# A change to a kernel

A Trainium2 kernel in raw Bass. Each change is traced through the code before it is run; then its result is given, and at the end why.

## The inputs

From the reference program:

~~~python
D_MODEL = 1024
BATCH = 1
SEQ = 512
DEPTH = 2
RMS_EPS = 1e-6
ROPE_THETA = 500000.0
HEAD_DIM = 64
ROPE_DIMS = HEAD_DIM // 4
Q_BLOCK = 128
NEG_INF = -1e30
MLSTM_HEADS = 4
MLSTM_HEAD_DIM = D_MODEL // 2 // MLSTM_HEADS
MLSTM_W = MLSTM_HEADS * MLSTM_HEAD_DIM
MLSTM_CHUNK = 64
CONV_WIDTH = 4
DIFF_HEADS = 4
DIFF_HEAD_DIM = D_MODEL // 2 // DIFF_HEADS // 2
DIFF_W = DIFF_HEADS * 2 * DIFF_HEAD_DIM
NSA_HEADS = D_MODEL // HEAD_DIM
NSA_KV_HEADS = 4
NSA_HEAD_DIM = HEAD_DIM
NSA_Q_W = NSA_HEADS * NSA_HEAD_DIM
NSA_KV_W = NSA_KV_HEADS * NSA_HEAD_DIM
CMP_BLOCK = 32
CMP_STRIDE = 16
CMP_HIDDEN = 256
SEL_BLOCK = 64
N_SEL = 6
N_LOCAL = 2
WINDOW = 256
NSA_Q_BLOCK = 32
FORCE_SCORE = 1e4
FFN_HIDDEN = -(-8 * D_MODEL // (3 * 256)) * 256
EVEN_SPLITS = (2 * MLSTM_W, MLSTM_W, MLSTM_W, MLSTM_HEADS, MLSTM_HEADS, DIFF_W, DIFF_W, DIFF_W)
ODD_SPLITS = (NSA_Q_W,) + (NSA_KV_W,) * 6 + (3 * NSA_HEADS,)
kernel_name = "hybrid_mlstm_diffattn_nsa_swiglu"
~~~

The reference program's inputs, by name, type and shape:

~~~text
x: float32 [1, 512, 1024]
l0_mix_norm: float32 [1024]
l0_w_in: float32 [1024, 3592]
l0_conv_w: float32 [4, 1024]
l0_b_igate: float32 [4]
l0_b_fgate: float32 [4]
l0_mlstm_norm: float32 [4, 128]
l0_lam_q1: float32 [64]
l0_lam_k1: float32 [64]
l0_lam_q2: float32 [64]
l0_lam_k2: float32 [64]
l0_diff_norm: float32 [4, 128]
l0_w_out: float32 [1024, 1024]
l0_ffn_norm: float32 [1024]
l0_w_gate: float32 [1024, 2816]
l0_w_up: float32 [1024, 2816]
l0_w_down: float32 [2816, 1024]
l1_mix_norm: float32 [1024]
l1_w_in: float32 [1024, 2608]
l1_cmp_pos_k: float32 [32, 64]
l1_cmp_w1_k: float32 [2048, 256]
l1_cmp_w2_k: float32 [256, 64]
l1_cmp_pos_v: float32 [32, 64]
l1_cmp_w1_v: float32 [2048, 256]
l1_cmp_w2_v: float32 [256, 64]
l1_b_gate: float32 [16, 3]
l1_w_out: float32 [1024, 1024]
l1_ffn_norm: float32 [1024]
l1_w_gate: float32 [1024, 2816]
l1_w_up: float32 [1024, 2816]
l1_w_down: float32 [2816, 1024]
final_norm: float32 [1024]
~~~

## The kernel

This version passes the check below. Parts that the changes do not touch are left out, as marked.

~~~python
from contextlib import ExitStack
import concourse.bass as bass
from concourse import mybir
ALU = mybir.AluOpType
ACT = mybir.ActivationFunctionType
AX = mybir.AxisListType
F32 = mybir.dt.float32
F32R = mybir.dt.float32r
P = 128
D = 1024
T = 512
KT = D // P
TT = T // P
FFN = 2816
HT = FFN // P
HALF = HT // 2
EPS = 1e-6
BIG = 1e30
GROUPS, HEADS, HD = 4, 16, 64
NSEL = 6
NCMP, CPAD = 31, 32
CHUNKS = 16
CCOLS = GROUPS * NCMP
LAM_INIT = 0.2
UNIT = HALF * P
RAW, SPL = 4, 2
ABANKS = 4
C_CONV, C_MLN, C_DFN, C_POSK, C_POSV, PROWS = 40, 72, 76, 80, 96, 112
# ... lines 29 to 31 left out
def shape_constants():
# ... lines 33 to 45 left out
    col = np.arange(P)
# ... lines 47 to 69 left out
FIRST = {}
# ... lines 71 to 84 left out
TILES = ([("X", b) for b in range(8)] + [("PAR", 0)] + [("QK", m) for m in range(8)] + [("IF", 0)]
         + [("VM", i) for i in range(4)] + [("O", m) for m in range(4)] + [("QD", m) for m in range(4)]
         + [("KD", m) for m in range(4)] + [("VD", i) for i in range(4)]
         + [(kind, h) for h in range(4) for kind in ("MH", "DEN", "DO")] + [("HB", h) for h in range(8)]
         + [("WO0", m) for m in range(8)] + [("UP0", t) for t in range(2 * HT)] + [("DN0", m) for m in range(8)]
         + [("KC", 0), ("KC", 1), ("VC", 0), ("VC", 1), ("GT", 0), ("Q", 0), ("GTT", 0)]
         + [("Q", m) for m in range(1, 8)]
# ... lines 92 to 99 stand in the diff
def plan_banks():
    bank, used, nxt = {}, [0] * ABANKS, 0
    for kind, k in TILES:
        if kind in ("DN0", "DN1"):
            b, nxt = k % 2, 2
        elif kind in ("UP0", "UP1"):
# ... lines 106 to 108 left out
        bank[kind, k] = (b, used[b])
# ... lines 110 to 129 left out
def gain_at(n, m, it=0):
    c = GAIN[n] + m
    return slice(c, c + 1) if isinstance(it, int) else bass.ds(it * 2 + c, 1)
def tile_at(m, it=0, step=2):
    return slice(m * T, (m + 1) * T) if isinstance(it, int) else bass.ds(it * (step * T) + m * T, T)
def trunk(nc, A, consts, out):
    with ExitStack() as ctx:
        at = [(nc.sbuf_base + 31) // 32 * 32]
        def place(name, width, dt=F32, offset=None):
            o = at[0] if offset is None else offset
            if offset is None:
                at[0] += (4 * width + 31) // 32 * 32
            return nc.alloc_sbuf_tensor_at(name, [P, width], dt, offset=o)[:, :]
        sems = {}
        def S(name):
            if name not in sems:
                sems[name] = ctx.enter_context(nc.semaphore(name))
            return sems[name]
        kc = place("shape_constants", K_END)
        par = place("feature_params", PROWS)
        hT = place("residual", KT * T)
        y_at = at[0]
# ... lines 152 to 155 left out
        wh = [place(f"w_high{s}", UNIT, F32R) for s in range(SPL)]
        wl = [place(f"w_low{s}", UNIT, F32R) for s in range(SPL)]
        tmp = [place(f"work{s}", 516) for s in range(4)]
        rcol = place("rcol", 4)
        msq = place("msq", 4)
# ... lines 161 to 179 left out
        neghalf = place("neg_half", 32)
        arena = at[0]
        assert arena + 4 * 2 * HT * T <= nc.sbuf_usable_end, (arena + 4 * 2 * HT * T, nc.sbuf_usable_end)
        def row(name, first, rows, dt=F32):
            return place(name, rows * T, dt, arena + 4 * first * T)
# ... lines 185 to 201 left out
        Gh = row("ffn_high", 0, HT, F32R)
        Gl = row("ffn_low", HT, HT, F32R)
        qraw = row("q_raw", 0, 8)
        gpre = row("gate_pre", 7, 1)[0:48, :]
        selm = row("sel_mask", 0, 4)
        tk = row("topk_work", 4, 2)
        qrot = row("q_rot", 8, 8)
        ksd = row("k_sel_dup", 16, 4)
        kwd = row("k_win_dup", 20, 4)
        vsw = row("v_sel_win", 24, 4)
        oacc = row("o_rows", 28, 8)
        kvd = [row("k_cmp_dup", 28, 4), row("v_cmp_dup", 32, 4)]
        kph = row("cmp_in_high", 36, 4, F32R)
        kpl = row("cmp_in_low", 40, 4, F32R)
        sr = [row(f"score{s}", 36 + s if s < 3 else 6, 1) for s in range(4)]
        eT = [row(f"probs_T{s}", 39 + s if s < 3 else 7, 1) for s in range(4)]
        vcb = row("vc_blocks", 42, 2)
# ... lines 219 to 230 stand in the diff
            return A[name].rearrange("(k p) n -> p k n", p=P)
        w_in0, w_in1 = rows("l0_w_in"), rows("l1_w_in")
        w_out = [rows("l0_w_out"), rows("l1_w_out")]
        w_gate = [rows("l0_w_gate"), rows("l1_w_gate")]
        w_up = [rows("l0_w_up"), rows("l1_w_up")]
        w_down = [rows("l0_w_down"), rows("l1_w_down")]
        w1 = {"C1K": rows("l1_cmp_w1_k"), "C1V": rows("l1_cmp_w1_v")}
        def ps(tile):
            return abank[BANK[tile][0]]
        def col(m, n=P):
            return slice(m * n, (m + 1) * n)
        def tcol(m):
            return slice(m * T, (m + 1) * T)
        def bank_free(tile):
            return S(f"bank_free{BANK[tile][0]}")
        def wait_bank(eng, tile, it=0, per=0):
            n = BANK[tile][1]
            if n:
                eng.wait_ge(bank_free(tile), n + it * per)
        def wait_taken(eng, tile, it=0, per=0):
            eng.wait_ge(bank_free(tile), BANK[tile][1] + 1 + it * per)
        def wait_unit(eng, u, it=0, per=0):
            eng.wait_ge(S("unit_done"), u + 1 + it * per)
        def width(u):
            return WIDTH.get(stage_of(u)[0], KT * P)
        def load(eng, u, view, src, it=0, per=0):
# ... lines 257 to 261 left out
        def split_high(act, u, it=0, per=0):
# ... lines 263 to 266 left out
            if u >= SPL:
                wait_unit(act, u - SPL, it, per)
# ... lines 269 to 271 left out
            act.activation(dst, src, ACT.Copy).then_inc(S("split_high"), 1)
        def split_low(dve, u, it=0, per=0):
# ... lines 274 to 284 left out
        def take_probs(eng, n):
# ... lines 286 to 290 left out
            if on_act(n):
                eng.activation(eT[n % 4][:, 0:w], aux[:, 2 + n % 2, 0:w], ACT.Copy).then_inc(S("probs_by_act"), 1)
            else:
                eng.tensor_copy(eT[n % 4][:, 0:w], aux[:, 2 + n % 2, 0:w]).then_inc(S("probs_by_dve"), 1)
# ... lines 295 to 298 left out
        def _(sp):
            sp.dma_start(kc[:, 0:256], consts[:, 0:256]).then_inc(S("ident_in"), 16)
            for i in range(TT):
                sp.dma_start(xnat[:, i * D:(i + 1) * D], A["x"][0, i * P:(i + 1) * P, :]).then_inc(S(f"x_in{i}"), 16)
# ... lines 303 to 307 left out
            sp.dma_start(prow[C_MLN:C_DFN, 0:P], A["l0_mlstm_norm"]).then_inc(S("params_in"), 16)
            sp.dma_start(prow[C_DFN:C_POSK, 0:P], A["l0_diff_norm"]).then_inc(S("params_in"), 16)
# ... lines 310 to 337 left out
            def load_ffn(layer):
                u0 = FIRST[f"UP{layer}"]
                with sp.Fori(0, HT // 2) as it:
                    for c in range(4):
                        w = (w_gate if c % 2 == 0 else w_up)[layer]
                        tile = raw[(u0 + c) % RAW][:, 0:KT * P].rearrange("p (k n) -> p k n", n=P)
                        load(sp, u0 + c, tile, w[:, :, bass.ds(it * 256 + (c // 2) * P, P)], it, 4)
                u0 = FIRST[f"DN{layer}"]
                with sp.Fori(0, 4) as it:
                    for c in range(4):
                        tile = raw[(u0 + c) % RAW].rearrange("p (k n) -> p k n", n=P)
                        load(sp, u0 + c, tile, w_down[layer][:, HALF * (c % 2):HALF * (c % 2 + 1),
                                                             bass.ds(it * 256 + (c // 2) * P, P)], it, 4)
            for u in range(RAW):
                load_unit(u)
            sp.dma_start(kc[:, 256:K_END], consts[:, 256:K_END]).then_inc(S("consts_in"), 16)
            for u in range(RAW, FIRST["UP0"]):
                load_unit(u)
            load_ffn(0)
            for u in range(FIRST["KC"], FIRST["UP1"]):
# ... lines 358 to 365 stand in the diff
        def _(pe):
            def mm3(o, ah, al, bh, bl, first, last):
                pe.matmul(o, ah, bh, start=first, stop=False)
                pe.matmul(o, ah, bl, start=False, stop=False)
                return pe.matmul(o, al, bh, start=False, stop=last)
            def unit_split(u, it=0, per=0):
                pe.wait_ge(S("split_low"), u + 1 + it * per)
            def feature_unit(u, tile, y_ready=None, it=0, per=0, uses=0):
                s = u % SPL
                unit_split(u, it, per)
                wait_bank(pe, tile, it, uses)
                for k in range(KT):
                    if y_ready:
                        pe.wait_ge(S(y_ready[0]), y_ready[1] + k)
                    mm = mm3(ps(tile)[:, :], wh[s][:, col(k)], wl[s][:, col(k)], yh[:, tcol(k)], yl[:, tcol(k)],
                             k == 0, k == KT - 1)
                mm.then_inc(S("unit_done"), 1)
            def token_unit(u, tiles, j):
# ... lines 384 to 393 left out
                mm.then_inc(S("unit_done"), 1)
            def narrow_unit(u, tile, n):
# ... lines 396 to 401 left out
                mm.then_inc(S("unit_done"), 1)
            def norm_columns(n):
                pe.wait_ge(S("sq_sum"), 9 * n)
                for i in range(TT):
                    mm = pe.matmul(aux[:, 0, 2 * i:2 * i + 2], tmp[0][:, col(i)], ones[:, 0:2], start=True, stop=True)
                mm.then_inc(S("norm_cols"), 1)
            def norm_rows(n):
                pe.wait_ge(S("norm_diag"), n + 1)
                pe.matmul(aux[:, 1, :], ones, tmp[3][:, 0:T], start=True, stop=True).then_inc(S("norm_rows"), 1)
            pe.wait_ge(S("ident_in"), 16)
            for b in range(8):
                i, half = b // 2, b % 2
# ... lines 414 to 535 left out
            for h in range(8):
                pe.wait_ge(S("head_diag"), h + 1)
                wait_bank(pe, ("HB", h))
                pe.matmul(ps(("HB", h))[:, :], ones, dg[h % 4], start=True, stop=True).then_inc(S("head_rows"), 1)
            def out_projection(layer):
                u0 = FIRST[f"WO{layer}"]
                for m in range(8):
                    if m == 0 and layer == 0:
                        feature_unit(u0, ("WO0", 0), ("mix_low", 1))
                    else:
                        if m == 0:
                            pe.wait_ge(S("mix_low"), 16)
                        feature_unit(u0 + m, (f"WO{layer}", m))
            def ffn(layer):
                n = 1 + 2 * layer
                u0, up = FIRST[f"UP{layer}"], f"UP{layer}"
                feature_unit(u0, (up, 0), ("y_low", 8 * n + 1))
                norm_columns(2 * layer + 1)
                feature_unit(u0 + 1, (up, 1))
                norm_rows(n)
                feature_unit(u0 + 2, (up, 2))
                feature_unit(u0 + 3, (up, 3))
                with pe.Fori(0, HT // 2 - 1) as it:
# ... lines 559 to 576 stand in the diff
            feature_unit(u, ("KC", 0), ("y_low", 17))
            norm_columns(2)
            feature_unit(u + 1, ("KC", 1))
            norm_rows(2)
            for m in range(2):
                feature_unit(FIRST["VC"] + m, ("VC", m))
            narrow_unit(FIRST["GT"], ("GT", 0), 48)
            for m in range(8):
                feature_unit(FIRST["Q"] + m, ("Q", m))
                if m == 0:
                    wait_taken(pe, ("GT", 0))
                    wait_bank(pe, ("GTT", 0))
                    for i in range(TT):
                        mm = pe.transpose(ps(("GTT", 0))[:, 48 * i:48 * i + 48], gpre[:, col(i)], ident[0:48, 0:48])
                    mm.then_inc(S("gates_turned"), 1)
            def hidden_unit(name, j):
# ... lines 593 to 605 left out
                mm.then_inc(S("unit_done"), 1)
# ... lines 607 to 670 left out
            def set_scores(n):
# ... lines 672 to 676 left out
                else:
                    pe.wait_ge(S("c_masked"), TT)
# ... lines 679 to 717 left out
            for q in range(8):
                i, half = TT - 1 - q // 2, q % 2
# ... lines 720 to 722 left out
                else:
                    wait_probs(pe, NSETS - 1)
                    wait_probs(pe, NSETS - 2)
                for m in range(4):
                    f = i * D + (4 * half + m) * P
                    mm = pe.transpose(aux[:, 2 + q % 2, col(m)], oacc[:, f:f + P], ident)
# ... lines 729 to 743 stand in the diff
                act.activation(yh[:, tile_at(m, it)], hT[:, tile_at(m, it)], ACT.Copy,
                               scale=par[:, gain_at(n, m, it)]).then_inc(S("y_high"), 1)
            def square(n, m, it=0):
                if 9 * (n - 1) + m:
                    act.wait_ge(S("sq_sum"), 9 * (n - 1) + m + it * 2)
                act.activation(tmp[1 + m % 2][:, 0:T], hT[:, tile_at(m, it)], ACT.Square).then_inc(S("sq"), 1)
            def norm_rows(n):
                act.wait_ge(S("norm_rows"), n + 1)
                act.activation(rinv, aux[:, 1, :], ACT.Copy).then_inc(S("rinv"), 1)
            def taken_scaled(dst, tile, i):
                act.activation(dst, ps(tile)[:, :], ACT.Copy, scale=rcol[:, i:i + 1]).then_inc(bank_free(tile), 1)
            for i in range(TT):
# ... lines 756 to 762 left out
                act.activation(hT.rearrange("p (m t) -> p m t", t=T)[:, 4:8, col(i)],
                               ps(("X", b))[:, :].rearrange("p (m t) -> p m t", t=P), ACT.Copy)\
                   .then_inc(bank_free(("X", b)), 1)
# ... lines 766 to 775 left out
            def post(u):
                name, j = stage_of(u)
                if name == "QK":
                    act.wait_ge(S("conv"), 4 * (j + 1))
                    act.activation(qk[:, tcol(j)], tmp[2 + j % 2][:, 0:T], ACT.Silu).then_inc(S("qk_done"), 1)
# ... lines 781 to 784 left out
                elif name == "VM" and j == 2:
# ... lines 786 to 788 left out
                    act.activation(grow[0:4, 0:T], grow[0:4, 0:T], ACT.Exp, scale=-1.0).then_inc(S("f_soft"), 1)
                    act.wait_ge(S("f_soft"), 2)
                    act.activation(grow[0:4, 0:T], grow[0:4, 0:T], ACT.Ln, bias=1.0).then_inc(S("f_soft"), 1)
                elif name == "O":
                    wait_taken(act, ("O", j))
                    act.activation(so[:, tcol(j)], so[:, tcol(j)], ACT.Sigmoid).then_inc(S("sig_o"), 1)
                    if j == 2:
                        act.wait_ge(S("u_col"), 1)
                        act.activation(emcol, aux[:, 0, 16:32], ACT.Exp).then_inc(S("exp_negm"), 1)
                        for h in range(3):
                            act.wait_ge(S("negM_rows"), h + 1)
                            act.activation(nmb[:, tcol(h)], aux[:, 1 + h, :], ACT.Copy).then_inc(S("negM_taken"), 1)
                elif name == "QD" and j == 2:
                    act.wait_ge(S("negM_rows"), 4)
                    act.activation(nmb[:, tcol(3)], aux[:, 0, :], ACT.Copy).then_inc(S("negM_taken"), 1)
# ... lines 804 to 823 left out
                elif name in ("KS", "KW"):
                    if u == FIRST["KS"]:
                        act.wait_ge(S("kc_product"), 1)
                        act.activation(kcd, ps(("KCD", 0))[:, 0:P], ACT.Copy).then_inc(bank_free(("KCD", 0)), 1)
# ... lines 828 to 833 left out
                elif name in ("C1K", "C1V") and j == 3:
# ... lines 835 to 837 left out
                    for hc in range(2):
                        product = ps((name, hc))[:, 0:CCOLS].rearrange("p (g n) -> p g n", n=NCMP)
                        if name == "C1K":
                            dst = hid[:, col(hc)].rearrange("p (g n) -> p g n", n=CPAD)[:, :, 0:NCMP]
                        else:
                            product = product.unsqueeze(2).to_broadcast([P, GROUPS, 4, NCMP])
                            dst = vhid[hc].rearrange("p (g h n) -> p g h n", h=4, n=CPAD)[:, :, :, 0:NCMP]
                        act.activation(dst, product, ACT.Silu).then_inc(bank_free((name, hc)), 1)
# ... lines 846 to 869 left out
            def cmp_take(i):
                act.wait_ge(S("c_turned"), i + 1)
                act.activation(cT[i], aux[:, 2, :], ACT.Copy).then_inc(S("c_probsT"), 1)
            def cmp_high(e):
# ... lines 874 to 877 left out
                act.activation(kph[:, c * CCOLS:(c + 1) * CCOLS].rearrange("p (g n) -> p g n", n=NCMP),
                               cmp_view(v, c), ACT.Identity,
                               bias=par[:, C_POSK + e:C_POSK + e + 1]).then_inc(S("cmp_high"), 1)
# ... lines 881 to 891 left out
            def down_post(layer, m, it=0):
# ... lines 893 to 897 left out
                else:
                    act.activation(hg[:, tile_at(m, it)], hT[:, tile_at(m, it)], ACT.Copy,
                                   scale=par[:, gain_at(n, m, it)]).then_inc(S("gained"), 1)
                square(n, m, it)
            def ffn(layer):
                u0, n = FIRST[f"UP{layer}"], 1 + 2 * layer
                for c in range(4):
                    split_high(act, u0 + SPL + c)
# ... lines 906 to 908 left out
                with act.Fori(0, HT // 2 - 2) as it:
                    for c in range(4):
                        split_high(act, u0 + SPL + 4 + c, it, 4)
                        ffn_post(layer, 2 + c // 2, c % 2, it)
                for c in range(4):
                    split_high(act, u0 + SPL + 2 * HT - 4 + c)
# ... lines 915 to 921 stand in the diff
                post(u)
            def decay_exp(n):
                act.wait_ge(S("m_log"), n + 1)
                act.activation(dbuf[n % 2][:, 0:T - n % 4 * P], dbuf[n % 2][:, 0:T - n % 4 * P], ACT.Exp)\
                   .then_inc(S("m_exp"), 1)
            decay_exp(0)
            for n in range(STEPS0):
                if 3 <= n < 19:
# ... lines 930 to 933 left out
                    act.activation(tmp[2 + m % 2][:, 0:(m % 4 + 1) * P], aux[:, 3, 0:(m % 4 + 1) * P], ACT.Copy)\
# ... lines 935 to 944 left out
                if n in LEAVES:
# ... lines 946 to 949 left out
                    act.activation(tmp[turn % 2][:, 0:T], num(k), ACT.Square).then_inc(S("head_sq"), 1)
                    if k < 4:
                        act.wait_ge(S("m_sum"), 4 * k + 4)
                        act.activation(dencol[:, 4 * k:4 * k + 4],
                                       ps(("DEN", k))[:, 0:8].rearrange("p (i w) -> p i w", w=2)[:, :, 0], ACT.Abs)\
                           .then_inc(bank_free(("DEN", k)), 1)
# ... lines 956 to 964 left out
            for h in range(8):
# ... lines 966 to 969 left out
                act.activation(yh[:, tcol(h)], num(h), ACT.Copy).then_inc(S("mix_high"), 1)
# ... lines 971 to 981 left out
            for n in range(0, NSETS + 4, 2):
# ... lines 983 to 993 left out
                for m in (n - 4, n - 3):
                    if m >= 0 and on_act(m):
                        if m == 0:
                            act.wait_ge(S("c_sum"), 2 * TT)
                        take_probs(act, m)
            for q in range(8):
                i, half = TT - 1 - q // 2, q % 2
                act.wait_ge(S("o_turned"), q + 1)
                act.activation(yh.rearrange("p (m t) -> p m t", t=T)[:, 4 * half:4 * half + 4, col(i)],
                               aux[:, 2 + q % 2, :].rearrange("p (m t) -> p m t", t=P), ACT.Copy)\
                   .then_inc(S("mix_high"), 1)
            for u in range(FIRST["WO1"], FIRST["UP1"]):
                if u < FIRST["UP1"] - 1:
# ... lines 1007 to 1018 stand in the diff
                dve.wait_ge(S("y_high"), 8 * n + m + 1 + it * 2)
                dve.scalar_tensor_tensor(out=yl[:, tile_at(m, it, 2)], in0=hT[:, tile_at(m, it, 2)],
                                         scalar=par[:, gain_at(n, m, it)],
                                         in1=yh[:, tile_at(m, it, 2)].bitcast(F32),
                                         op0=ALU.mult, op1=ALU.subtract).then_inc(S("y_low"), 1)
            def mean_square(n):
                if n == 0:
                    dve.wait_ge(S("x_sq"), TT)
                    src = ssx
                else:
                    dve.wait_ge(S("norm_cols"), n)
                    src = aux[:, 0, 0:8].rearrange("p (i w) -> p i w", w=2)[:, :, 0]
                dve.tensor_scalar(msq, src, 1.0 / D, EPS, ALU.mult, ALU.add).then_inc(S("msq"), 1)
            def norm_diag(n):
                dve.wait_ge(S("rcol"), n + 1)
                dve.tensor_tensor(tmp[3][:, 0:T].rearrange("p (i t) -> p i t", t=P),
                                  ident.unsqueeze(1).to_broadcast([P, TT, P]),
                                  rcol.unsqueeze(2).to_broadcast([P, TT, P]), ALU.mult).then_inc(S("norm_diag"), 1)
# ... lines 1037 to 1042 left out
            for b in range(0, 8, 2):
                i = b // 2
                dve.wait_ge(S("x_turned"), b + 1)
                dve.tensor_copy(hT.rearrange("p (m t) -> p m t", t=T)[:, 0:4, col(i)],
                                ps(("X", b))[:, :].rearrange("p (m t) -> p m t", t=P)).then_inc(bank_free(("X", b)), 1)
            dve.wait_ge(S("par_turned"), 1)
            dve.tensor_copy(par, ps(("PAR", 0))[:, 0:PROWS]).then_inc(bank_free(("PAR", 0)), 1)
# ... lines 1050 to 1070 left out
            def post(u):
                name, j = stage_of(u)
                if name == "QK":
# ... lines 1074 to 1076 left out
                    take(tmp[j % 2][:, 3:3 + T], ("QK", j)).then_inc(bank_free(("QK", j)), 1)
# ... lines 1078 to 1081 left out
                    dve.tensor_scalar(acc, tmp[j % 2][:, 3:3 + T], par[:, C_CONV + 24 + j:C_CONV + 25 + j], None,
                                      ALU.mult).then_inc(S("conv"), 1)
                    for k in (2, 1, 0):
                        dve.wait_ge(S("conv"), 4 * j + 3 - k)
                        dve.scalar_tensor_tensor(out=acc, in0=tmp[j % 2][:, k:k + T],
                                                 scalar=par[:, C_CONV + 8 * k + j:C_CONV + 8 * k + j + 1], in1=acc,
                                                 op0=ALU.mult, op1=ALU.add).then_inc(S("conv"), 1)
                elif name == "IF":
# ... lines 1090 to 1092 left out
                    dve.tensor_tensor(fpre, ps(("IF", 0))[32:36, :], rinv[32:36, :], ALU.mult)\
                       .then_inc(bank_free(("IF", 0)), 1)
                    wait_taken(dve, ("IF", 0))
                    dve.tensor_scalar(fpre, fpre, bif[0:4, 1:2], None, ALU.add).then_inc(S("f_pre"), 1)
# ... lines 1097 to 1114 left out
                elif name == "O":
                    wait_unit(dve, u)
                    take(so[:, tcol(j)], ("O", j)).then_inc(bank_free(("O", j)), 1)
                    if j == 2:
                        dve.wait_ge(S("gate_cols"), 1)
                        dve.tensor_copy(ucol, aux[:, 0, 0:16]).then_inc(S("u_col"), 1)
                elif name in ("QD", "KD", "KS", "KW"):
# ... lines 1122 to 1129 left out
                    take(tmp[r % 2][:, 0:T], (name, j)).then_inc(bank_free((name, j)), 1)
# ... lines 1131 to 1138 left out
                elif name == "Q":
                    wait_unit(dve, u)
                    r = 8 + j
                    take(qraw[:, tcol(j)], ("Q", j)).then_inc(bank_free(("Q", j)), 1)
# ... lines 1143 to 1145 left out
                    if j == 0:
                        dve.wait_ge(S("gates_turned"), 1)
                        dve.tensor_tensor(gates.rearrange("p (i n) -> p i n", n=48),
                                          ps(("GTT", 0))[:, 0:192].rearrange("p (i n) -> p i n", n=48),
                                          bgate.unsqueeze(1).to_broadcast([P, TT, 48]), ALU.add)\
                           .then_inc(bank_free(("GTT", 0)), 1)
                    for c in range(3 * j, min(3 * j + 3, CHUNKS)):
                        cmp_low(c)
                elif name in ("KC", "VC"):
# ... lines 1155 to 1166 left out
                    o.then_inc(bank_free((name, j)), 1)
                elif name == "GT":
                    wait_unit(dve, u)
                    take(gpre, ("GT", 0), hi=48).then_inc(bank_free(("GT", 0)), 1)
# ... lines 1171 to 1175 left out
                elif name in ("WO0", "WO1"):
                    wait_unit(dve, u)
                    dve.tensor_tensor(hT[:, tcol(j)], ps((name, j))[:, :], hT[:, tcol(j)], ALU.add)\
                       .then_inc(bank_free((name, j)), 1)
# ... lines 1180 to 1186 left out
            def token_take(u, dst):
                wait_unit(dve, u)
                name, _ = stage_of(u)
                for i in (1, 3):
                    dve.tensor_scalar(dst[:, tcol(i)], ps((name, i))[:, :], rcol[:, i:i + 1], None, ALU.mult)\
                       .then_inc(bank_free((name, i)), 1)
            def cmp_shift(i):
# ... lines 1194 to 1197 left out
                dve.tensor_tensor(tmp[i % 2][:, 0:T].rearrange("p (k a n) -> p a k n", a=2, n=CPAD),
                                  aux[:, 0:2, 0:256].rearrange("p a (k n) -> p a k n", n=CPAD),
                                  kc[:, K_CADD + i * CPAD:K_CADD + (i + 1) * CPAD].unsqueeze(1).unsqueeze(1)
                                  .to_broadcast([P, 2, 8, CPAD]), ALU.add).then_inc(S("c_masked"), 1)
# ... lines 1202 to 1206 left out
            def cmp_probs(i):
                x3 = tmp[i % 2][:, 0:T].rearrange("p (h n) -> p h n", n=CPAD)
                dve.wait_ge(S("c_exp"), i + 1)
                dve.tensor_reduce(rsum, x3, AX.X, ALU.add).then_inc(S("c_rsum"), 1)
                dve.wait_ge(S("c_rsum"), i + 1)
                dve.reciprocal(coef, rsum).then_inc(S("c_coef"), 1)
                if i == 0:
                    dve.tensor_tensor(x3, x3, kc[:, K_VIS:K_VIS + CPAD].unsqueeze(1).to_broadcast([P, 16, CPAD]),
                                      ALU.mult).then_inc(S("c_cut"), 1)
# ... lines 1216 to 1219 left out
            def cmp_low(e):
# ... lines 1221 to 1223 left out
                dve.scalar_tensor_tensor(out=kpl[:, k].rearrange("p (g n) -> p g n", n=NCMP), in0=cmp_view(v, c),
                                         scalar=par[:, C_POSK + e:C_POSK + e + 1],
                                         in1=kph[:, k].bitcast(F32).rearrange("p (g n) -> p g n", n=NCMP),
                                         op0=ALU.add, op1=ALU.subtract).then_inc(S("cmp_low"), 1)
            def gate_rows():
# ... lines 1229 to 1235 left out
                dve.tensor_tensor_scan(g[2], g[7], g[1], 0.0, ALU.mult, ALU.add).then_inc(s, 1)
                dve.wait_ge(s, 3)
                dve.scalar_tensor_tensor(out=g[3], in0=ipre, scalar=bif[0:4, 0:1], in1=g[2],
                                         op0=ALU.add, op1=ALU.subtract).then_inc(s, 1)
# ... lines 1240 to 1242 left out
                dve.scalar_tensor_tensor(out=g[5], in0=g[2], scalar=-1.0, in1=g[4],
                                         op0=ALU.mult, op1=ALU.subtract).then_inc(s, 1)
                dve.tensor_scalar(g[6], g[4], -1.0, None, ALU.mult).then_inc(s, 1)
            def ffn_post(layer, t, c, it=0):
# ... lines 1247 to 1249 left out
                if c == 0:
                    if t >= 2:
                        dve.wait_ge(S("ffn_prod"), n - 1 + it * 2)
                    take(tmp[2 * (t % 2)][:, 0:T], tile).then_inc(bank_free(tile), 1)
                    if t >= 1:
                        ffn_low(layer, t - 1, it)
                else:
                    take(tmp[2 * (t % 2) + 1][:, 0:T], tile).then_inc(bank_free(tile), 1)
            def ffn_low(layer, t, it=0):
                dve.wait_ge(S("ffn_high"), HT * layer + t + 1 + it * 2)
                dve.tensor_tensor(Gl[:, tile_at(t, it)], tmp[2 * (t % 2) + 1][:, 0:T],
                                  Gh[:, tile_at(t, it)].bitcast(F32), ALU.subtract).then_inc(S("ffn_low"), 1)
            def down_post(layer, m, it=0):
                wait_unit(dve, FIRST[f"DN{layer}"] + 2 * m + 1, it, 4)
                tile = (f"DN{layer}", m)
                dve.tensor_tensor(hT[:, tile_at(m, it, 2)], ps(tile)[:, :], hT[:, tile_at(m, it, 2)], ALU.add)\
                   .then_inc(bank_free(tile), 1)
                if layer == 0:
                    norm_low(2, m, it)
            def ffn(layer):
                u0, n = FIRST[f"UP{layer}"], 1 + 2 * layer
# ... lines 1271 to 1277 left out
                with dve.Fori(0, HT // 2 - 2) as it:
                    for c in range(4):
                        split_low(dve, u0 + SPL + 4 + c, it, 4)
                        ffn_post(layer, 2 + c // 2, c % 2, it)
                for c in range(4):
                    split_low(dve, u0 + SPL + 2 * HT - 4 + c)
                    ffn_post(layer, HT - 2 + c // 2, c % 2)
                ffn_low(layer, HT - 1)
                u0 = FIRST[f"DN{layer}"]
                with dve.Fori(0, 3) as it:
                    for c in range(4):
                        split_low(dve, u0 + SPL + c, it, 4)
                        if c % 2:
# ... lines 1291 to 1297 stand in the diff
                post(u)
            def take_squares(turn, k):
                dve.wait_ge(S("head_ss"), turn + 1)
                dve.tensor_scalar(hss[:, 4 * k:4 * k + 4],
                                  aux[:, 2, 0:8].rearrange("p (i w) -> p i w", w=2)[:, :, 0],
                                  1.0 / P, None if k < 4 else EPS, ALU.mult, ALU.bypass if k < 4 else ALU.add)\
                   .then_inc(S("head_ss_taken"), 1)
                if k < 4:
# ... lines 1306 to 1309 left out
                    dve.tensor_tensor(d, d, d, ALU.mult).then_inc(s, 1)
                    dve.wait_ge(s, 3 * k + 2)
                    dve.wait_ge(S("head_ss_taken"), turn + 1)
                    dve.scalar_tensor_tensor(out=hss[:, 4 * k:4 * k + 4], in0=d, scalar=EPS,
                                             in1=hss[:, 4 * k:4 * k + 4], op0=ALU.mult, op1=ALU.add).then_inc(s, 1)
            def decay_log(n):
# ... lines 1316 to 1320 left out
                dve.tensor_scalar(dbuf[n % 2][:, 0:T - j * P], nmb[:, h * T + j * P:(h + 1) * T],
                                  ucol[:, 4 * j + h:4 * j + h + 1], 0.0, ALU.add, ALU.min).then_inc(S("m_log"), 1)
# ... lines 1323 to 1341 left out
            def diff_mix(m):
# ... lines 1343 to 1350 left out
                dve.tensor_scalar(a, a, coef[:, c:c + 1], None, ALU.mult).then_inc(s, 1)
                dve.wait_ge(s, 3 * m + 3)
                dve.scalar_tensor_tensor(out=a, in0=b, scalar=coef[:, c + 1:c + 2], in1=a,
                                         op0=ALU.mult, op1=ALU.add).then_inc(S("d_mix"), 1)
            decay_log(0)
            for n in range(STEPS0):
                if n in LEAVES:
# ... lines 1358 to 1360 left out
                    dve.tensor_copy(num(k), ps(tile)[:, :]).then_inc(bank_free(tile), 1)
# ... lines 1362 to 1370 left out
            for h in range(9):
                if h < 8:
                    dve.wait_ge(S("head_rows"), h + 1)
                    dve.scalar_tensor_tensor(out=num(h), in0=num(h),
                                             scalar=par[:, C_MLN + h:C_MLN + h + 1], in1=ps(("HB", h))[:, :],
                                             op0=ALU.mult, op1=ALU.mult).then_inc(bank_free(("HB", h)), 1)
# ... lines 1377 to 1391 left out
            def select_step(k):
# ... lines 1393 to 1406 left out
                elif k == 1:
                    dve.tensor_reduce(imp, j4[:, :, 0:3], AX.X, ALU.add).then_inc(s, 1)
# ... lines 1409 to 1411 left out
                elif k == 3:
                    dve.scalar_tensor_tensor(out=i8, in0=ph.rearrange("p (g j r) -> p g j r", j=8, r=4)[:, :, 0:7, 3],
                                             scalar=0.5, in1=i8, op0=ALU.mult, op1=ALU.add).then_inc(s, 1)
# ... lines 1415 to 1431 left out
                elif k == 9:
                    dve.tensor_tensor(gt, gt, eq, ALU.add).then_inc(s, 1)
                elif k == 10:
                    dve.tensor_reduce(rank, gt.rearrange("p (b k) -> p b k", k=8), AX.X, ALU.add).then_inc(s, 1)
                elif k == 11:
                    dve.tensor_scalar(selb, rank, NSEL - 0.5, -BIG, ALU.is_ge, ALU.mult).then_inc(s, 1)
# ... lines 1438 to 1443 left out
            def cmp_out(i):
                dve.wait_ge(S("gates"), 1)
                for half in range(2):
                    tile = ("OC", 2 * i + half)
                    dve.wait_ge(S("c_sum"), 2 * i + half + 1)
                    g = gate_of(i, half, 0)
                    dve.tensor_tensor(oacc[:, i * D + half * T:i * D + (half + 1) * T].rearrange("p (h d) -> p h d", d=HD),
                                      ps(tile)[:, :].rearrange("p (h d) -> p h d", d=HD),
                                      g.unsqueeze(2).to_broadcast([P, 8, HD]), ALU.mult).then_inc(bank_free(tile), 1)
            cmp_out(0)
            cmp_out(1)
            def set_max(n):
# ... lines 1456 to 1468 left out
                dve.tensor_tensor_reduce(sr[n % 4][:, 0:w], aux[:, n % 2, 0:w], mask, -(HD ** -0.5), BIG,
                                         ALU.add, ALU.min, nmx[:, n % 16:n % 16 + 1]).then_inc(S("s_max"), 1)
            def batch_out(b):
                i, win, h = set_of(8 * b)
                half, c = h // 8, 8 * (b % 2)
# ... lines 1474 to 1482 left out
                dve.tensor_tensor(tmp[b % 2][:, 0:T].rearrange("p (h d) -> p h d", d=HD),
                                  ps(tile)[:, :].rearrange("p (h d) -> p h d", d=HD),
                                  coef[:, c:c + 8].unsqueeze(2).to_broadcast([P, 8, HD]), ALU.mult)\
                   .then_inc(bank_free(tile), 1)
# ... lines 1487 to 1500 left out
            for q in range(8):
                i, half = TT - 1 - q // 2, q % 2
                dve.wait_ge(S("mix_high"), 8 + q + 1)
                dve.tensor_tensor(yl.rearrange("p (m t) -> p m t", t=T)[:, 4 * half:4 * half + 4, col(i)],
                                  aux[:, 2 + q % 2, :].rearrange("p (m t) -> p m t", t=P),
                                  yh.bitcast(F32).rearrange("p (m t) -> p m t", t=T)[:, 4 * half:4 * half + 4, col(i)],
                                  ALU.subtract).then_inc(S("mix_low"), 1)
            for u in range(FIRST["WO1"], FIRST["UP1"]):
                if u < FIRST["UP1"] - 1:
# ... lines 1510 to 1522 stand in the diff
            pool.wait_ge(S("half_ready"), 1)
            pool.dma_start(bif[0:4, 0:1], A["l0_b_igate"].unsqueeze(1)).then_inc(S("small_in"), 16)
            pool.dma_start(bif[0:4, 1:2], A["l0_b_fgate"].unsqueeze(1)).then_inc(S("small_in"), 16)
            pool.dma_start(bgate, A["l1_b_gate"].rearrange("h b -> (h b)").partition_broadcast(P))\
               .then_inc(S("small_in"), 16)
            for n, name in enumerate(("l0_lam_q1", "l0_lam_k1", "l0_lam_q2", "l0_lam_k2")):
                pool.dma_start(lamv[:, 64 * n:64 * n + 64], A[name].partition_broadcast(P)).then_inc(S("small_in"), 16)
            for hc in range(2):
# ... lines 1531 to 1533 left out
                pool.dma_start(w2v[:, col(hc, HD)], A["l1_cmp_w2_v"][hc * P:(hc + 1) * P, :])\
                   .then_inc(S("small_in"), 16)
            def rms(n):
                pool.wait_ge(S("msq"), n + 1)
                pool.tensor_tensor(rcol, msq, neghalf[:, 0:4], ALU.pow).then_inc(S("rcol"), 1)
            def rope(r, src, dst):
# ... lines 1540 to 1542 left out
                pool.tensor_tensor(a, src, ropec, ALU.mult).then_inc(s, 1)
                pool.tensor_tensor(b, b, ropes, ALU.mult).then_inc(s, 1)
                pool.wait_ge(s, 3 * r + 2)
                pool.tensor_tensor(dst, a, b, ALU.add).then_inc(s, 1)
            def sum_square(n, m, it=0):
                base = 9 * (n - 1)
                pool.wait_ge(S("sq"), 8 * (n - 1) + m + 1 + it * 2)
                pool.wait_ge(S("sq_sum"), base + m + 1 + it * 2)
                pool.tensor_tensor(tmp[0][:, 0:T], tmp[0][:, 0:T], tmp[1 + m % 2][:, 0:T], ALU.add)\
                    .then_inc(S("sq_sum"), 1)
            def clear_sum(n):
                pool.wait_ge(S("sq"), 8 * (n - 1) + 1)
                pool.memset(tmp[0][:, 0:T], 0.0).then_inc(S("sq_sum"), 1)
            def ffn(layer):
                rms(1 + 2 * layer)
                def product(t, it=0):
                    pool.wait_ge(S("silu"), HT * layer + t + 1 + it * 2)
                    wait_taken(pool, (f"UP{layer}", 2 * t + 1), it, 1)
                    up = tmp[2 * (t % 2) + 1][:, 0:T]
                    pool.tensor_tensor(up, tmp[2 * (t % 2)][:, 0:T], up, ALU.mult).then_inc(S("ffn_prod"), 1)
                product(0)
                product(1)
                with pool.Fori(0, HT // 2 - 1) as it:
                    product(2, it)
# ... lines 1567 to 1575 stand in the diff
                    pool.wait_ge(S("head_den"), 3 * k + 3)
                pool.tensor_tensor(hrc[:, 4 * k:4 * k + 4], hss[:, 4 * k:4 * k + 4], neghalf[:, 0:4], ALU.pow)\
                    .then_inc(S("head_rms"), 1)
            rms(0)
            pool.wait_ge(S("consts_in"), 16)
            for j in range(4):
                rope(j, tmp[j % 2][:, 0:T], qd[:, tcol(j)])
            for j in range(4):
                rope(4 + j, tmp[j % 2][:, 0:T], kd[:, tcol(j)])
            for n in range(16):
                pool.wait_ge(S("m_exp"), n + 1)
                d = dbuf[n % 2][:, 0:P]
                pool.tensor_tensor(d, d, kc[:, K_TRI:K_TRI + P], ALU.mult).then_inc(S("m_cut"), 1)
# ... lines 1589 to 1601 left out
            rms(2)
            for j in range(8):
                rope(8 + j, qraw[:, tcol(j)], qrot[:, tcol(j)])
            for r in range(16, 20):
                rope(r, tmp[r % 2][:, 0:T], tmp[r % 2][:, 0:T])
            for b in range(NSETS // 8):
                i, win, h = set_of(8 * b)
                wait_taken(pool, ("OB", b))
                o = oacc[:, i * D + (h // 8) * T:i * D + (h // 8 + 1) * T]
                if b:
                    pool.wait_ge(S("o_added"), b)
                pool.tensor_tensor(o, o, tmp[b % 2][:, 0:T], ALU.add).then_inc(S("o_added"), 1)
            clear_sum(3)
# ... lines 1615 to 1621 stand in the diff
        'l1_cmp_w1_v', 'l1_cmp_w2_v', 'l1_b_gate', 'l1_w_out', 'l1_ffn_norm', 'l1_w_gate', 'l1_w_up', 'l1_w_down',
        'final_norm']
def kernel(**inputs):
    import numpy as _np
    import concourse.bacc as _bacc
    from concourse import mybir as _mybir
# ... lines 1628 to 1640 left out
~~~

## The check

Each version is built for the chip and then run in the instruction-level simulator with its race detector on. The run must end, and the outputs must be finite and agree with the reference within bounds. A version can fail by a data race, a semaphore race, a deadlock, NaN or inf, wrong values, a read of memory that it has not written, or a refusal by the build. The simulator fills memory that was never written with NaN and refuses most reads of bytes that still belong to an earlier tile.

## Change 1, to the kernel above

~~~diff
--- before.py
+++ after.py
@@ -92,8 +92,7 @@
          + [("C1K", 0), ("C1K", 1), ("KS", 0), ("KCD", 0), ("KS", 1), ("KW", 0), ("KW", 1), ("C1V", 0), ("C1V", 1)]
          + [("VSW", i) for i in range(4)]
          + [("OC", k) for k in range(8)] + [("OB", k) for k in range(16)]
-         + [("WO1", m) for m in range(8)] + [("UP1", t) for t in range(2 * HT)] + [("DN1", m) for m in range(8)]
-         + [("FIN", b) for b in range(8)])
+         + [("WO1", m) for m in range(8)] + [("UP1", t) for t in range(2 * HT)] + [("DN1", m) for m in range(8)])
 STEPS0 = 22
 HEAD_TURN = [2 * h + d for d in range(2) for h in range(4)]
 LEAVES = {4 * h + 5 + 2 * d: (2 * h + d, 4 * d + h) for h in range(4) for d in range(2)}
@@ -219,12 +218,13 @@
         vhid = [row(f"v_hidden{s}", 28 + s, 1) for s in range(2)]
         cT = [row(f"cmp_probs_T{i}", 36 + i, 1) for i in range(TT)]
         hg = place("h_gained", KT * T, F32, y_at)
-        orow = row("out_rows", 0, 8)
+        orow = place("out_rows", KT * T, F32, y_at + 4 * KT * T)
         abank = [ctx.enter_context(nc.psum_tensor(f"acc{b}", [P, T], F32)) for b in range(ABANKS)]
         aux = ctx.enter_context(nc.psum_tensor("aux", [P, 4, T], F32))
         ident = kc[:, K_IDENT:K_IDENT + P]
         ones = kc[:, K_ONES:K_ONES + P]
         ropec, ropes = kc[:, K_ROPEC:K_ROPEC + T], kc[:, K_ROPES:K_ROPES + T]
+        FIN = [[abank[2], abank[3]], [aux[:, 2, :], aux[:, 3, :]], [abank[0], aux[:, 1, :]], [abank[2], abank[3]]]
         def num(k):
             return (qk if k < 4 else qd)[:, (k % 4) * T:(k % 4 + 1) * T]
         def rows(name):
@@ -358,8 +358,8 @@
                 load_unit(u)
             load_ffn(1)
             for i in range(TT):
-                wait_taken(sp, ("FIN", 2 * i))
-                wait_taken(sp, ("FIN", 2 * i + 1))
+                sp.wait_ge(S("out_low"), i + 1)
+                sp.wait_ge(S("out_high"), i + 1)
                 sp.dma_start(out[0, i * P:(i + 1) * P, :], orow[:, i * D:(i + 1) * D]).then_inc(S("out_done"), 16)
             sp.wait_ge(S("out_done"), 16 * TT)
         @block.tensor
@@ -559,18 +559,76 @@
                     for c in range(4):
                         feature_unit(u0 + 4 + c, (up, 4 + c), None, it, 4, 1)
                 u0, dn = FIRST[f"DN{layer}"], f"DN{layer}"
-                with pe.Fori(0, 4) as it:
+                def down_unit(c, it):
+                    u, tile, half = u0 + c, (dn, c // 2), c % 2
+                    unit_split(u, it, 4)
+                    if half == 0:
+                        wait_bank(pe, tile, it, 1)
+                    pe.wait_ge(S("ffn_low"), HT * layer + (HT - 6 if half == 0 else HT))
+                    for k in range(HALF):
+                        g = tcol(half * HALF + k)
+                        mm = mm3(ps(tile)[:, :], wh[u % SPL][:, col(k)], wl[u % SPL][:, col(k)],
+                                 Gh[:, g], Gl[:, g], half == 0 and k == 0, half == 1 and k == HALF - 1)
+                    mm.then_inc(S("unit_done"), 1)
+                with pe.Fori(0, 4 - layer) as it:
                     for c in range(4):
-                        u, tile, half = u0 + c, (dn, c // 2), c % 2
-                        unit_split(u, it, 4)
-                        if half == 0:
-                            wait_bank(pe, tile, it, 1)
-                        pe.wait_ge(S("ffn_low"), HT * layer + (HT - 6 if half == 0 else HT))
-                        for k in range(HALF):
-                            g = tcol(half * HALF + k)
-                            mm = mm3(ps(tile)[:, :], wh[u % SPL][:, col(k)], wl[u % SPL][:, col(k)],
-                                     Gh[:, g], Gl[:, g], half == 0 and k == 0, half == 1 and k == HALF - 1)
-                        mm.then_inc(S("unit_done"), 1)
+                        down_unit(c, it)
+                if layer == 1:
+                    down_unit(0, 3)
+                    down_unit(1, 3)
+                    last_tile(u0 + 14)
+            def fin_turn(i, m, sem=None):
+                f = m * T + i * P
+                mm = pe.transpose(FIN[i][m // 4][:, col(m % 4)], hg[:, f:f + P], ident)
+                if sem:
+                    mm.then_inc(S(sem), 1)
+            def last_tile(u0):
+                def product(c, h):
+                    u = u0 + c
+                    tokens = slice(256 * h, 256 * h + 256)
+                    if h == 0:
+                        unit_split(u)
+                    for k in range(HALF):
+                        g = slice((c * HALF + k) * T + 256 * h, (c * HALF + k) * T + 256 * h + 256)
+                        mm = mm3(ps(("DN1", 7))[:, tokens], wh[u % SPL][:, col(k)], wl[u % SPL][:, col(k)],
+                                 Gh[:, g], Gl[:, g], c == 0 and k == 0, c == 1 and k == HALF - 1)
+                    if c == 1:
+                        mm.then_inc(S("half_done"), 1)
+                def early_turns(i):
+                    for m in range(7):
+                        fin_turn(i, m, "fin_low" if m == 3 else None)
+                def late_sums(h):
+                    pe.wait_ge(S("half_square"), h + 1)
+                    for i in (2 * h, 2 * h + 1):
+                        mm = pe.matmul(aux[:, 0, 2 * i:2 * i + 2], tmp[2][:, col(i)], ones[:, 0:2],
+                                       start=False, stop=True, skip_group_check=True)
+                    mm.then_inc(S("half_cols"), 1)
+                    pe.wait_ge(S("half_gained"), h + 1)
+                wait_bank(pe, ("DN1", 7))
+                product(0, 0)
+                pe.wait_ge(S("gained"), 7)
+                wait_taken(pe, ("UP1", 2 * HT - 2))
+                wait_taken(pe, ("UP1", 2 * HT - 1))
+                early_turns(0)
+                early_turns(1)
+                pe.wait_ge(S("sq_sum"), 27 + 8)
+                for i in range(TT):
+                    pe.matmul(aux[:, 0, 2 * i:2 * i + 2], tmp[0][:, col(i)], ones[:, 0:2],
+                              start=(i == 0), stop=False, skip_group_check=True)
+                product(1, 0)
+                product(0, 1)
+                late_sums(0)
+                fin_turn(0, 7, "fin_high")
+                fin_turn(1, 7, "fin_high")
+                wait_taken(pe, ("DN1", 6))
+                early_turns(2)
+                product(1, 1)
+                pe.wait_ge(S("out_low"), 1)
+                pe.wait_ge(S("out_high"), 1)
+                early_turns(3)
+                late_sums(1)
+                fin_turn(2, 7, "fin_high")
+                fin_turn(3, 7, "fin_high")
             out_projection(0)
             ffn(0)
             u = FIRST["KC"]
@@ -729,15 +787,6 @@
                 mm.then_inc(S("o_turned"), 1)
             out_projection(1)
             ffn(1)
-            norm_columns(4)
-            for b in range(8):
-                i, half = b // 2, b % 2
-                wait_bank(pe, ("FIN", b))
-                pe.wait_ge(S("gained"), 4 * half + 4)
-                for m in range(4):
-                    f = (4 * half + m) * T + i * P
-                    mm = pe.transpose(ps(("FIN", b))[:, col(m)], hg[:, f:f + P], ident)
-                mm.then_inc(S("fin_turned"), 1)
         @block.scalar
         def _(act):
             def norm_y(n, m, it=0):
@@ -915,7 +964,7 @@
                     ffn_post(layer, HT - 2 + c // 2, c % 2)
                 for c in range(16):
                     split_high(act, FIRST[f"DN{layer}"] + SPL + c)
-                    if c % 2:
+                    if c % 2 and (layer, c) != (1, 15):
                         down_post(layer, c // 2)
             for u in range(FIRST["WO0"]):
                 split_high(act, u + SPL)
@@ -1007,12 +1056,20 @@
                     split_high(act, u + SPL)
                 post(u)
             ffn(1)
-            act.wait_ge(S("rcol"), 5)
-            for b in range(1, 8, 2):
-                i = b // 2
-                act.wait_ge(S("fin_turned"), b + 1)
-                act.activation(orow[:, i * D + T:i * D + 2 * T], ps(("FIN", b))[:, :], ACT.Copy,
-                               scale=rcol[:, i:i + 1]).then_inc(bank_free(("FIN", b)), 1)
+            for h in range(2):
+                tokens = slice(7 * T + 256 * h, 7 * T + 256 * h + 256)
+                act.wait_ge(S("half_added"), h + 1)
+                if h == 0:
+                    act.wait_ge(S("sq_sum"), 27 + 7)
+                act.activation(tmp[2][:, 256 * h:256 * h + 256], hT[:, tokens], ACT.Square)\
+                   .then_inc(S("half_square"), 1)
+                act.activation(hg[:, tokens], hT[:, tokens], ACT.Copy, scale=par[:, gain_at(4, 7)])\
+                   .then_inc(S("half_gained"), 1)
+                act.wait_ge(S("out_scale"), h + 1)
+                for i in (2 * h, 2 * h + 1):
+                    act.wait_ge(S("fin_high"), i + 1)
+                    act.activation(orow[:, i * D + T:i * D + 2 * T], FIN[i][1][:, :], ACT.Copy,
+                                   scale=rcol[:, i:i + 1]).then_inc(S("out_high"), 1)
         @block.vector
         def _(dve):
             def norm_low(n, m, it=0, step=1):
@@ -1291,7 +1348,7 @@
                             down_post(layer, c // 2, it)
                 for c in range(4):
                     split_low(dve, u0 + SPL + 12 + c)
-                    if c % 2:
+                    if c % 2 and (layer, c) != (1, 3):
                         down_post(layer, 6 + c // 2)
             for u in range(FIRST["WO0"]):
                 split_low(dve, u + SPL)
@@ -1510,13 +1567,20 @@
                     split_low(dve, u + SPL)
                 post(u)
             ffn(1)
-            mean_square(4)
-            dve.wait_ge(S("rcol"), 5)
-            for b in range(0, 8, 2):
-                i = b // 2
-                dve.wait_ge(S("fin_turned"), b + 1)
-                dve.tensor_scalar(orow[:, i * D:i * D + T], ps(("FIN", b))[:, :], rcol[:, i:i + 1], None, ALU.mult)\
-                   .then_inc(bank_free(("FIN", b)), 1)
+            for h in range(2):
+                tokens = slice(256 * h, 256 * h + 256)
+                dve.wait_ge(S("half_done"), h + 1)
+                dve.tensor_tensor(hT[:, 7 * T + 256 * h:7 * T + 256 * h + 256], ps(("DN1", 7))[:, tokens],
+                                  hT[:, 7 * T + 256 * h:7 * T + 256 * h + 256], ALU.add).then_inc(S("half_added"), 1)
+                dve.wait_ge(S("half_cols"), h + 1)
+                dve.tensor_scalar(msq[:, 2 * h:2 * h + 2],
+                                  aux[:, 0, 4 * h:4 * h + 4].rearrange("p (i w) -> p i w", w=2)[:, :, 0],
+                                  1.0 / D, EPS, ALU.mult, ALU.add).then_inc(S("msq"), 1)
+                dve.wait_ge(S("out_scale"), h + 1)
+                for i in (2 * h, 2 * h + 1):
+                    dve.wait_ge(S("fin_low"), i + 1)
+                    dve.tensor_scalar(orow[:, i * D:i * D + T], FIN[i][0][:, :], rcol[:, i:i + 1], None, ALU.mult)\
+                       .then_inc(S("out_low"), 1)
         @block.gpsimd
         def _(pool):
             pool.memset(neghalf, -0.5).then_inc(S("half_ready"), 1)
@@ -1567,9 +1631,11 @@
                     product(3, it)
                 n = 2 + 2 * layer
                 clear_sum(n)
-                with pool.Fori(0, KT // 2) as it:
+                with pool.Fori(0, KT // 2 - layer) as it:
                     sum_square(n, 0, it)
                     sum_square(n, 1, it)
+                if layer == 1:
+                    sum_square(n, 6)
             def head_rms(turn, k):
                 pool.wait_ge(S("head_ss_taken"), turn + 1)
                 if k < 4:
@@ -1615,7 +1681,10 @@
             for m in range(KT):
                 sum_square(3, m)
             ffn(1)
-            rms(4)
+            for h in range(2):
+                half = slice(2 * h, 2 * h + 2)
+                pool.wait_ge(S("msq"), 4 + h + 1)
+                pool.tensor_tensor(rcol[:, half], msq[:, half], neghalf[:, half], ALU.pow).then_inc(S("out_scale"), 1)
 _INS = ['x', 'l0_mix_norm', 'l0_w_in', 'l0_conv_w', 'l0_b_igate', 'l0_b_fgate', 'l0_mlstm_norm', 'l0_lam_q1',
         'l0_lam_k1', 'l0_lam_q2', 'l0_lam_k2', 'l0_diff_norm', 'l0_w_out', 'l0_ffn_norm', 'l0_w_gate', 'l0_w_up',
         'l0_w_down', 'l1_mix_norm', 'l1_w_in', 'l1_cmp_pos_k', 'l1_cmp_w1_k', 'l1_cmp_w2_k', 'l1_cmp_pos_v',
~~~

### Trace

1. Hunks in order.
 - `TILES` loses the eight `FIN` entries.
 - `orow` moves from arena row 0 to `y_at + 4 * KT * T`. `FIN` becomes a table of views on `abank[0]`, `abank[2]`, `abank[3]` and `aux` banks 1 to 3.
 - sync: the output DMAs wait on `out_low` and `out_high`.
 - PE: `down_unit` is factored out. Layer 1 loops 3 times, adds two units, then runs `last_tile`, which splits DN1 tile 7 into token halves of 256 and interleaves final transposes and square sums. The old final block goes.
 - ACT and DVE: `down_post` for tile 7 is skipped in layer 1. Tails by half use `half_added`, `half_square`, `half_gained`, `half_cols`, `out_scale`, `out_low` and `out_high`.
 - Pool: the layer 1 square sums run 6 + 1 tiles, and `pow` runs by half into `rcol`.

2. Banks of the last tiles. `plan_banks` gives `b, nxt = k % 2, 2` for DN tiles, so DN1 tile 6 is in `abank[0]` and tile 7 in `abank[1]`. The UP rule is left out; four units a trip with one reuse per bank (`it, 4, 1`) is consistent with t mod 4, placing UP1 42 and 43 in banks 2 and 3. The transposes for tokens 0 wait `wait_taken` on both of those tiles. No tile follows DN1, so removing FIN shifts no other bank.

3. Does the new `orow` overwrite live data? Its layout neighbours (lines 152 to 155) are left out; `hg` takes the first KT*T words at `y_at`, and `orow` the next KT*T. The normalised inputs are last read by the UP1 products, long before any output scaling. The first writes to `orow` wait `out_scale`, which follows `half_cols` on PE, after all UP1 and most DN1 products. Keeping it off `Gh` matters, because `product(1, 1)` still reads `Gh` when token block 0 is written. The exact buffer at the new address is not printed, so this closes only as far as its order.

4. Counts for the square sums. For n = 4, base is 27. `clear_sum` makes `sq_sum` 28, tiles 0 to 5 make it 34, and `sum_square(n, 6)` makes it 35. ACT waits 27+7 = 34 before overwriting `tmp[2]`, last read by tile 5: closed. PE waits 35 before it reads `tmp[0]`: closed. `msq` has four increments from n = 0 to 3; Pool waits 5 then 6, met in order by the two halves.

5. Accumulation in `aux` bank 0. The early sums use `start=(i == 0)`: i = 0 clears the bits of the bank, and i = 1 to 3 find them clear and overwrite their own columns. `late_sums` uses `start=False` and adds. The Trainium skill's PSUM page allows exactly this form for disjoint columns. For half 1 PE writes columns 4:8 of a bank that DVE read in half 0, but `pe.wait_ge(S("out_low"), 1)` stands between, and `out_low` 1 follows `out_scale` 1, which follows the `msq` read. Closed.

6. The product group in bank 1. PE order is `product(0, 0)`, transposes, sums, `product(1, 0)`, `product(0, 1)`, `late_sums(0)`, then more transposes, `product(1, 1)`. `product(0, 1)` opens with `start=True`, clearing the bits of the whole bank. Does that break half 0? Columns 0:256 were complete after `product(1, 0)`, and clearing leaves data alone; half 1's own group then opens and ends without another start. Values are sound.

7. Who else is in bank 1 then? `product(1, 0)` ends with `mm.then_inc(S("half_done"), 1)`, making it 1. PE goes straight to `product(0, 1)`: `if h == 0: unit_split(u)` is skipped, and no wait exists at its head. Its 11 × 3 = 33 matmuls write `ps(("DN1", 7))[:, 256:512]`. Meanwhile DVE, released by `dve.wait_ge(S("half_done"), h + 1)` at 1, runs `tensor_tensor` with `ps(("DN1", 7))[:, tokens]`, columns 0:256. Both are `abank[1]`, 512 fp32 = one 2 KiB bank, on all 128 partitions.

8. Is that overlap ordered by anything? The next PE wait is `half_square` in `late_sums(0)`, after all of `product(0, 1)`. `half_square` itself needs `half_added`, DVE's read. So PE never waits for that read before writing. Disjoint columns do not help: the PSUM page says TensorE writing and VectorE reading the same bank and quadrant at once raises `PSUM_COLLISION`, even at disjoint columns, and must be guarded by a semaphore per bank. The 33 matmuls of 256 columns take a few microseconds from the very moment DVE is released, so the overlap is to be expected on any ordinary schedule.

9. The same question for half 1: the read of columns 256:512 waits `half_done` 2, after the last product; PE then writes `abank[2]`, `abank[3]`, `aux` banks. No conflict. `product(1, 1)` comes after `half_square` 1, so after DVE's first read. Only `product(0, 1)` collides.

10. Transposes. `FIN[0]` uses banks 2 and 3; `fin_low` fires after m = 3, when bank 2 is full and PE has gone on to bank 3. `fin_high` fires after m = 7. `FIN[2]` uses bank 0 after `wait_taken(pe, ("DN1", 6))` and `aux` 1, whose `rinv` read is long past. `FIN[3]` reuses banks 2 and 3 after `out_low` 1 and `out_high` 1, which free `FIN[0]`. Each is in a bank its reader owns alone.

11. Deadlock? PE waits `gained` 7, given by tile 6, which depends on units already issued. DVE in half 0 needs `half_cols` 1, which needs ACT's `half_square` 1, which needs `half_added` 1: a chain. `out_low` 1 needs `fin_low` 1 and `out_scale` 1, both before the PE wait on it; `out_high` 1 needs `fin_high` 1, also earlier. DVE and ACT half 0 need `fin_low` 2 and `fin_high` 2, both issued before `product(1, 1)`. No cycle. Unit 15's split needs only unit 13 done, from `down_unit(1, 3)`, so the missing `unit_done` increments are harmless on the visible lines.

12. SBUF by half: `tmp[2]` columns 256:512 are squared after `half_added` 2, while PE's half 0 sums read columns 0:256. `hg` tile 7 is read after `half_gained`. Both closed.

13. Weighing: arithmetic, counts and liveness hold up. The fault met is step 8's, an unordered PE write and DVE read in PSUM bank 1. It should be reported as a bank conflict under the race check. The remaining doubt is whether the check's detector works by bank or by bytes.

Verdict before the run: it fails with a data race (chance of passing: 14 in 100).

### Result

The version failed with a data race.

~~~text
PsumBankConflict: PSUM bank conflict (core 0): DVE READ(acc1) and the earlier PE WRITE(acc1) both use PSUM bank 1, partitions 0-31, and nothing orders them: the earlier instruction is PE instruction #6144 and engine DVE is only synchronized with PE instructions through #6125.
Prior Instruction I-5358 :  PE Matmult out=[dt.float32@acc1_set+256:[[512, 128], [1, 256]]] in=[dt.float32r@ffn_high_119_set+3328:[[11264, 128], [1, 256]], dt.float32r@w_high0_59_set+768:[[1408, 128], [1, 128]]] start_tensor_calc=False stop_tensor_calc=False tile_size=(128, 128) tile_position=(0, 0) 
Current Instruction I-9156 : DVE TensorTensor wait:S[half_done]>=1 out=[dt.float32@residual_51_set+3584:[[4096, 128], [1, 256]]] in=[dt.float32@acc1_set:[[512, 128], [1, 256]], dt.float32@residual_51_set+3584:[[4096, 128], [1, 256]]] op=AluOpType.add  update:S[half_added]++1
~~~

## Trying a fix

Steps 7 and 8 found this: matmul I-5358 (PE #6144, `acc1_set+256`) belongs to `product(0, 1)`, while DVE I-9156 reads `acc1_set` columns 0:256 after `half_done` 1, synchronized only through #6125. PE must wait for `half_added` 1 before that product; columns and token halves can stay.

~~~diff
--- before.py
+++ after.py
@@ -617,4 +617,5 @@
                               start=(i == 0), stop=False, skip_group_check=True)
                 product(1, 0)
+                pe.wait_ge(S("half_added"), 1)
                 product(0, 1)
                 late_sums(0)
~~~

`half_added` 1 fires when the DVE add has read bank 1, so every write of `product(0, 1)` follows it. The add needs only `half_done` 1, issued before the new wait, and earlier DVE work on tile 6, so no cycle appears. `product(1, 1)` and the second read were already ordered. The first fault may hide another: the split group in `aux` bank 0, or the left-out layout around `orow`. Neither looks wrong on the printed lines. Chance of passing: 84 in 100.

The patched version passed the check.

The run confirms that the wait on `half_added` 1 orders the pair and that nothing else trips the check, so neither risk the forecast names shows; the patched version was not run on a chip. It cures the fault and gives up only the overlap of `product(0, 1)` with DVE's first add. "PE must wait" is too strong: giving half 1 another PSUM bank would also do, with `FIN` and the bank waits adjusted.

## Why change 1 failed

The rule that decides the case is on the Trainium skill's PSUM page: two engines on one bank and quadrant must be ordered, disjoint columns included. Before the change DVE read a DN1 tile only after its last product, and PE's next tile went to the other bank; tile 7 was the last to use bank 1 before the `FIN` tiles, which started behind `wait_bank`.

A chip would likely be harmed: that page measured TensorE writes against VectorE reads raising `PSUM_COLLISION` (1004) and returning wrong data. Not run on this kernel.

The trace in hindsight. The forecast was right. One reason in step 3 is false: `product(1, 1)` reads `Gh` only from word 11 × 512 + 256 on, while the old `orow` covered words 0 to 4095, last read by `product(0, 1)` before `half_cols`, so that read was no reason to move `orow`; the verdict did not rest on it. Steps 7 and 8 decided it, and they hold. The numbers recount: `ffn_high` offset 3328 is 6 × 512 + 256 and `w_high0` offset 768 is 6 × 128, so k = 6; six full k steps are 18 matmuls, the reported one is the 19th of 33, and 6144 − 6125 = 19. The result settles the closing doubt of step 13: for two engines in one PSUM bank and quadrant, as PE and DVE here, the detector works by bank and not by bytes, since columns 256:512 and 0:256 do not overlap. Steps 2 and 3 rested on left-out lines (the UP bank rule and the layout near `y_at`). The "few microseconds" in step 8 is an estimate. No second fault was named, and the patched version's pass shows none under the check.

To carry over. When an accumulation tile is split into column halves so that one half is drained while the other is computed, check that the halves lie in different PSUM banks, or that the producer waits for the drain before its next write to that bank.
